# A change to a kernel

A Trainium2 kernel in Tile for eight cores. Each change is traced through the code before it is run; then its result is given, and at the end why.

## The inputs

From the reference program:

~~~python
D_MODEL = 1024
BATCH = 1
SEQ = 2048
DEPTH = 1
MIX_WIDTH = D_MODEL
ATTN_HEAD_DIM = 64
ATTN_WIDTH = MIX_WIDTH // 2
ATTN_HEADS = ATTN_WIDTH // ATTN_HEAD_DIM
ATTN_KV_HEADS = ATTN_HEADS // 4
ATTN_KV_WIDTH = ATTN_KV_HEADS * ATTN_HEAD_DIM
WINDOW = 128
ATTN_BLOCK = 128
HGRN_KEY_DIM = 128
HGRN_WIDTH = MIX_WIDTH - ATTN_WIDTH
HGRN_HEADS = HGRN_WIDTH // HGRN_KEY_DIM
HGRN_VAL_DIM = HGRN_WIDTH // HGRN_HEADS
HGRN_KEY_WIDTH = HGRN_HEADS * HGRN_KEY_DIM
CHUNK = 64
IN_SPLITS = (ATTN_WIDTH, ATTN_KV_WIDTH, ATTN_KV_WIDTH, HGRN_KEY_WIDTH, HGRN_KEY_WIDTH, HGRN_WIDTH, HGRN_WIDTH)
IN_COLS = sum(IN_SPLITS)
IN_OFFSETS = tuple(int(s) for s in np.cumsum(IN_SPLITS)[:-1])
D_FF = ((8 * D_MODEL) // 3 + 255) // 256 * 256
CONV_WIDTH = 3
N_MOD = 6
EPS = 1e-6
kernel_name = "hymba_style_swa_sink_hgrn2_convffn_adaln"
_drawn_inputs = setup_float32
def setup_float32(seed: int = 0) -> dict:
    key = jax.random.key(0)
    ks = jax.random.split(key, 18)
    f32 = jnp.float32
    def normal(k, shape, scale):
        return jax.random.normal(k, shape, f32) * scale
    def gain(k, shape):
        return 1.0 + 0.05 * jax.random.normal(k, shape, f32)
    return {
        "x": normal(ks[0], (BATCH, SEQ, D_MODEL), 1.0),
        "c": normal(ks[1], (BATCH, D_MODEL), 1.0),
        "ada_w": normal(ks[2], (DEPTH, D_MODEL, N_MOD * D_MODEL), 0.5 * D_MODEL ** -0.5),
        "ada_b": normal(ks[3], (DEPTH, N_MOD * D_MODEL), 0.02),
        "mix_norm_g": gain(ks[4], (DEPTH, D_MODEL)),
        "w_in": normal(ks[5], (DEPTH, D_MODEL, IN_COLS), D_MODEL ** -0.5),
        "b_in": normal(ks[6], (DEPTH, IN_COLS), 0.02),
        "attn_sinks": normal(ks[7], (DEPTH, ATTN_HEADS), 0.5),
        "attn_out_g": gain(ks[8], (DEPTH, ATTN_WIDTH)),
        "hgrn_lb_logits": normal(ks[9], (DEPTH + 1, HGRN_KEY_WIDTH), 0.5),
        "hgrn_out_g": gain(ks[10], (DEPTH, HGRN_WIDTH)),
        "w_out": normal(ks[11], (DEPTH, MIX_WIDTH, D_MODEL), MIX_WIDTH ** -0.5),
        "ffn_norm_g": gain(ks[12], (DEPTH, D_MODEL)),
        "w_up": normal(ks[13], (DEPTH, D_MODEL, 2 * D_FF), D_MODEL ** -0.5),
        "conv_w": normal(ks[14], (DEPTH, CONV_WIDTH, D_FF), CONV_WIDTH ** -0.5),
        "conv_b": normal(ks[15], (DEPTH, D_FF), 0.02),
        "w_down": normal(ks[16], (DEPTH, D_FF, D_MODEL), D_FF ** -0.5),
        "final_norm_g": gain(ks[17], (D_MODEL,)),
    }
def setup_float32(seed=0):
    import zlib
    import numpy as np
    out = dict(_drawn_inputs(seed))
    spreads = {}
    factors = {'mix_norm_g': 4.266,
     'b_in': 4.078,
     'attn_sinks': 200.0,
     'attn_out_g': 25.741,
     'hgrn_lb_logits': 8.0,
     'hgrn_out_g': 7.74,
     'ffn_norm_g': 4.108,
     'conv_b': 26.143}
    for name, (base, spread) in spreads.items():
        noise = np.random.default_rng([zlib.crc32(name.encode()), seed]).standard_normal(out[name].shape)
        drawn = base * np.exp(spread * noise) if base else spread * noise
        out[name] = __import__('jax').numpy.asarray(drawn.astype(out[name].dtype))
    for name, factor in factors.items():
        out[name] = (out[name] * factor).astype(out[name].dtype)
    return out
def setup_inputs():
    return {k: jnp.asarray(v).astype(jnp.bfloat16) for k, v in setup_float32(0).items()}
~~~

## The kernel

This version passes the check below. Parts that the changes do not touch are left out, as marked.

~~~python
import numpy as np
import concourse.bass as bass
import concourse.tile as tile
from concourse import mybir
from concourse.libnrt import PhysicalAddress, get_dma_mask_from_physical, logical_to_physical_core_id
A = mybir.AluOpType
AF = mybir.ActivationFunctionType
AX = mybir.AxisListType
BF = mybir.dt.bfloat16
F32 = mybir.dt.float32
U8 = mybir.dt.uint8
EPS = 1e-6
ALL = [list(range(8))]
# ... lines 14 to 16 left out
def _tables():
# ... lines 18 to 40 left out
    rb = np.zeros((8, 128, 128), np.float32)
# ... lines 42 to 48 left out
def kernel(tc, ins, outs):
# ... lines 50 to 54 left out
    rb_d = nc.inline_tensor(rb_np, name="rank_bf")
    x, out = ins["x"], outs[0]
    V, S, P, T, Q = nc.vector, nc.scalar, nc.gpsimd, nc.tensor, nc.sync
    def mm(o, l, r, st, sp, **k):
        return T.matmul(o, lhsT=l, rhs=r, start=st, stop=sp, **k)
    def dep(inst, on, sync=True):
        tc.add_manual_dep(inst.ins, on.ins.name, mybir.DependencyInfo(
            mybir.DependencyClass.Sync if sync else mybir.DependencyClass.NoSync, mybir.DependencyReason.DATA))
    with tc.sbuf_pool(name="main", bufs=1) as mp, tc.sbuf_pool(name="wts", bufs=9) as wp, \
# ... lines 64 to 68 left out
        def ps(tag, shape, dt=F32):
            return pp.tile(shape, dt, name="ps_" + tag, tag=tag)
        cb = mt([128, 1024], BF, "cb")
        ident, triT, pat, ones, perm = (cb[:, a:b] for a, b in ((0, 128), (128, 256), (256, 768), (768, 896), (896, 1024)))
        masks = mt([128, 576], U8, "masks")
        rt = mt([128, 16], F32, "rt")
        rb = mt([128, 128], BF, "rb")
        stA = mt([128, 128], BF, "stA")
        stB = mt([128, 128], BF, "stB")
        vA = mt([128, 102], F32, "vA")
        vB = mt([128, 88], F32, "vB")
        Gf = mt([128, 8], F32, "Gf")
        modT = mt([128, 48], F32, "modT")
        xs = mt([128, 3, 1024], BF, "xs")
        x1 = mt([128, 2, 1024], BF, "x1")
        fg = mt([128, 1024], BF, "fg")
        gbm = mt([128, 1024], BF, "gbm")
        gbf = mt([128, 1024], BF, "gbf")
        h2T = mt([128, 8, 258], BF, "h2T")
        vT = mt([128, 22, 256], BF, "vT")
        ccol = mt([128, 1], BF, "ccol")
        scol = mt([128, 1], BF, "scol")
        mym = mt([128, 16], F32, "mym")
        mym2 = mt([128, 36], F32, "mym2")
# ... lines 93 to 97 left out
        def rstd(o, ss, n):
            V.tensor_scalar(out=o, in0=ss, scalar1=1.0 / n, scalar2=EPS, op0=A.mult, op1=A.add)
            P.tensor_tensor(out=o, in0=o, in1=nhalf[:, 0:o.shape[1]], op=A.pow)
        loads = []
        def load(o, i):
            d = Q.dma_start(out=o, in_=i)
            if len(loads) >= 3:
                dep(d, loads[-3])
            loads.append(d)
            return d
        def load_w(wt, src):
            load(wt[:, 0:4, 0:src.shape[2]], src[:, 0:4, :])
            load(wt[:, 4:8, 0:src.shape[2]], src[:, 4:8, :])
        ada = ins["ada_w"][0]
        with tc.sbuf_pool(name="p1", bufs=1) as p1:
            def t1(shape, dt, name, **k):
                return p1.tile(shape, dt, name=name, **k)
            w_ada1 = wtile("w_ada1")[:].rearrange("p a b -> p (a b)")[:, 0:2048]
            S.dma_start(out=ccol[:], in_=ins["c"].rearrange("o p -> p o"))
            Q.dma_start(out=w_ada1, in_=ada[:, 0:2048])
            S.dma_start(out=cb[:], in_=cb_d[:, :])
            pid = Q.partition_id()
            xb = x[0].rearrange("(b p) d -> b p d", p=128)
            Q.dma_start(out=xs[:, 1:3, :], in_=xb[bass.ds(pid * 2, 2)].rearrange("b p d -> p b d"))
            Q.dma_start(out=xs[:, 0, :], in_=xb[bass.ds((pid * 2 + 15) % 16, 1)].rearrange("b p d -> p (b d)"))
            P.memset(stA[:], 0.0)
            P.memset(stB[:], 0.0)
            rows = lambda ap, c=128: ap.rearrange("o (r c) -> (o r) c", c=c)
            P.dma_start(out=stA[0:48, :], in_=rows(ins["ada_b"]))
# ... lines 127 to 132 stand in the diff
            P.memset(nhalf[:], -0.5)
            W1 = 2 * 257 + 1
            d1 = t1([128, W1], BF, "d1")
            V.memset(d1[:], 0.0)
            for j in range(3):
                V.memset(d1[:, 257 * j:257 * j + 1], 1.0)
            zw = t1([128, 512], BF, "zw")
            V.memset(zw[:], 0.0)
            def warm(n):
                for _ in range(n):
                    pw = ps("att", [128, 512])
                    mm(pw[:], zw[:, 0:128], zw[:], True, True)
            warm(8)
            S.activation(scol[:], ccol[:], AF.Silu)
            pm = ps("mm", [128, 48])
            for j in range(16):
                mm(pm[:, j:j + 1], w_ada1[:, j * 128:(j + 1) * 128], scol[:], True, True)
            gate0 = V.tensor_copy(mym[:], pm[:, 0:16])
            with tc.collective(replica_groups=ALL, shared_outs=[ev1[:]], sems=1) as cc:
# ... lines 152 to 161 stand in the diff
                    for hf in range(2):
                        d = load(w[n][:, :, hf * 256:hf * 256 + 256], win[:, :, c0 + hf * 256:c0 + hf * 256 + 256])
                        dep(d, gate0)
                else:
                    load_w(w[n], win[:, :, c0:c0 + cn])
                if n == "q":
# ... lines 168 to 180 stand in the diff
            for n in range(2):
                wt = wtile("w_out%d" % n)
                load_w(wt, wo[:, :, n * 512:(n + 1) * 512])
                wout.append(wt)
            load(stB[0:66, :], ins["conv_w"].rearrange("o t (r c) -> (o t r) c", c=128))
            load(stB[66:88, :], rows(ins["conv_b"]))
            load(fg[:], ins["final_norm_g"].rearrange("(o d) -> o d", o=1).to_broadcast([128, 1024]))
            wup = ins["w_up"][0].rearrange("(k p) c -> p k c", p=128)
            wdn = ins["w_down"][0].rearrange("(k p) c -> p k c", p=128)
            def load_up(base, nm):
                l = []
                for gi in range(6):
                    wt = wtile("w_%s%d" % (nm, gi))
                    n = 512 if gi < 5 else 256
                    load_w(wt, wup[:, :, base + gi * 512:base + gi * 512 + n])
                    l.append(wt)
                return l
            wv = load_up(2816, "v")
            Fp, Fv, tots, kraw, Ks, qraw, Qs, score = [], [], [], [], [], [], [], []
            for g in range(2):
                f = t1([128, W1], F32, "Fp%d" % g)
                V.memset(f[:], 0.0)
                Fp.append(f)
                Fv.append(f[:, 0:514].rearrange("p (h t) -> p h t", t=257)[:, :, 1:257])
# ... lines 205 to 207 left out
            def junkt():
                return t1([128, 1024], BF, "junk", bufs=2)
# ... lines 210 to 225 left out
            pst = ps("tp", [128, 128], BF)
# ... lines 227 to 234 left out
            hT = t1([128, 8, 384], BF, "hT")
            for kk in range(8):
                tp = ps(("tp", "lev", "att", "mm")[kk % 4], [128, 384])
# ... lines 238 to 252 left out
            own = slice(128, 384)
            def projT(wt, c0, src, o):
                for kk in range(8):
                    m = mm(o, wt[:, kk, c0:c0 + 128], hT[:, kk, src], kk == 0, kk == 7)
                return m
            with tc.manual_schedule(engines={mybir.EngineType.PE}):
                for g in range(2):
                    pf = ps("mm", [128, 2, 256])
# ... lines 261 to 274 left out
                mineS = t1([128, 584], BF, "mineS")
                evS = t1([128, 8, 584], BF, "evS")
                KST = t1([128, 2, 4, 128], BF, "KST")
                Dm = mym2[:, 32:36]
                vi = t1([128, 2, 512], BF, "vi")
                def qproj(g):
                    pq = ps("mm", [128, 2, 256])
                    qr = t1([128, 2, 256], BF, "qraw%d" % g)
                    for h2 in range(2):
                        h = g * 2 + h2
                        lastq = projT(w["q"], h * 128, own, pq[:, h2, :])
                    for h2 in range(2):
                        h = g * 2 + h2
                        S.activation(qr[:, h2, :], pq[:, h2, :], AF.Silu, bias=b_in(6 + h))
                    qraw.append(qr)
                    qs = t1([128, 2, 256], BF, "Qs%d" % g)
                    V.tensor_tensor(out=qs[:], in0=qr[:], in1=Fv[g], op=A.mult)
                    Qs.append(qs)
                    return lastq
                for g in range(2):
                    tl = [Fv[g]]
                    n = 128
                    for l in range(7):
                        pv = tl[-1].rearrange("p h (b two) -> p h b two", two=2)
                        dst = t1([128, 2, n], F32, "tot%d_%d" % (g, l))[:]
                        V.tensor_tensor(out=dst, in0=pv[:, :, :, 0], in1=pv[:, :, :, 1], op=A.mult)
                        tl.append(dst)
                        n //= 2
# ... lines 303 to 308 stand in the diff
                vd = t1([128, 2, 128], BF, "vd")
                sg = t1([128, 2, 512], BF, "sg")
                qaT = t1([128, 4, 256], BF, "qaT")
# ... lines 312 to 326 stand in the diff
                        if kk == 3:
                            yield
                    S.activation(kT[:], pka[:], AF.Identity, bias=b_in(4))
                    yield
                    pva = ps("mm", [128, 3, 128])
                    for i in range(3):
                        for kk in range(8):
                            mm(pva[:, i, :], hT[:, kk, i * 128:(i + 1) * 128], w["kv"][:, kk, 128:256], kk == 0, False)
                        mm(pva[:, i, :], ones[0:1, :], brow[:, 1024:1152], False, True)
                        if i == 1:
                            yield
                    S.copy(va[:], pva[:])
                    P.tensor_tensor(out=vd[:], in0=va[:, 1:3, :], in1=va[:, 0:2, :], op=A.subtract)
                    pk2 = ps("mm", [128, 384])
# ... lines 341 to 357 stand in the diff
                            mm(pg[:], hT[:, kk, 128 + b * 128:256 + b * 128], w["g"][:, kk, :], kk == 0, False)
                            if kk == 3:
                                yield
                        mm(pg[:], ones[0:1, :], brow[:, 512:1024], False, True)
                        tg = t1([128, 512], BF, "tg1", bufs=2)
                        S.activation(tg[:], pg[:], AF.Tanh, scale=0.5)
                        V.scalar_tensor_tensor(out=sg[:, b, :], in0=tg[:], scalar=1.0, in1=pg[:], op0=A.add, op1=A.mult)
                        yield
                filler = fill()
                def fl(n=1):
                    for _ in range(n):
                        next(filler, None)
                scX = t1([128, 4, 128], BF, "scX")
                def lev_diag(g):
                    pl = ps("lev", [128, 4, 128])
                    for h2 in range(2):
                        for b in range(2):
                            mm(pl[:, h2 * 2 + b, :], kraw[g][:, h2, b * 128:(b + 1) * 128], qraw[g][:, h2, b * 128:(b + 1) * 128], True, True)
                    V.copy_predicated(score[g][:], masks[:, 0:128].unsqueeze(1).to_broadcast([128, 4, 128]), pl[:])
                anchors = []
                def lev_step(l, g):
                    B = 1 << l
                    nb = 256 // (2 * B)
                    qv = Qs[g][:].rearrange("p h (n two b) -> p h n two b", two=2, b=B)
                    kv = Ks[g][:].rearrange("p h (n two b) -> p h n two b", two=2, b=B)
                    if l < 7:
                        hn = 64 // B
                        pl = ps("lev", [128, 4, 64])
# ... lines 386 to 398 left out
                        pl = ps("lev", [128, 2, 128])
# ... lines 400 to 409 left out
                mixT = t1([128, 8, 256], BF, "mixT")
# ... lines 411 to 418 left out
                def att_scores(b, cp):
# ... lines 420 to 438 left out
                def att_t(b):
                    d = A_[b]
                    pe, den, es, nm = d["pe"], d["den"], d["es"], d["nm"]
                    V.tensor_tensor(out=es[:], in0=sinkf[:], in1=nm[:], op=A.add)
                    S.activation(es[:], es[:], AF.Exp)
                    ptp = ps("tp", [128, 8, 128], BF)
                    for h in range(8):
                        T.transpose(ptp[:, h, :], pe[:, h, :], ident)
                    d["pT"] = pT = t1([128, 8, 128], BF, "pT", bufs=2)
                    d["pTc"] = pTc = t1([128, 8, 128], BF, "pTc", bufs=2)
                    S.copy(pT[:], ptp[:])
                    V.tensor_tensor(out=pTc[:], in0=pT[:], in1=triT.unsqueeze(1).to_broadcast([128, 8, 128]), op=A.mult)
                    V.tensor_tensor(out=den[:], in0=den[:], in1=es[:], op=A.add)
                    V.reciprocal(den[:], den[:])
                def att_pv(b):
                    d = A_[b]
                    pT, pTc, den = d["pT"], d["pTc"], d["den"]
                    po = ps("tp", [128, 8, 64])
                    for h in range(8):
                        kvh = h // 4
                        mm(po[:, h, :], pT[:, h, :], va[:, b, kvh * 64:kvh * 64 + 64], True, False)
                        mm(po[:, h, :], pTc[:, h, :], vd[:, b, kvh * 64:kvh * 64 + 64], False, True)
                    d["at"] = at = t1([128, 512], BF, "at", bufs=2)
                    V.tensor_tensor(out=at[:].rearrange("p (h d) -> p h d", d=64), in0=po[:], in1=den[:].unsqueeze(2).to_broadcast([128, 8, 64]), op=A.mult)
                    ssa = t1([128, 1], F32, "ssa", bufs=2)
                    S.activation(junkt()[:, 0:512], at[:], AF.Square, accum_out=ssa[:])
                    rstd(ssa[:], ssa[:], 512)
                    d["dga"] = dga = t1([128, 128], BF, "dga", bufs=2)
                    V.tensor_scalar(out=dga[:], in0=ident, scalar1=ssa[:], scalar2=None, op0=A.mult)
                def att_out(b):
                    d = A_[b]
                    pt = ps("tp", [128, 4, 128])
# ... lines 471 to 474 left out
                O_ = [dict(), dict()]
                def hg_o(b):
                    po = ps("att", [128, 4, 128])
                    for h in range(4):
                        mm(po[:, h, :], score[h // 2][:, (h % 2) * 2 + b, :], vi[:, b, h * 128:(h + 1) * 128], h == 0, False, skip_group_check=True)
                        if b == 1:
                            mm(po[:, h, :], scX[:, h, :], vi[:, 0, h * 128:(h + 1) * 128], False, False, skip_group_check=True)
                    for h in range(4):
                        mm(po[:, h, :], Qs[h // 2][:, h % 2, b * 128:(b + 1) * 128], Sin[:, h, :], False, h == 3, skip_group_check=True)
                    ssr = t1([128, 4], F32, "ssr", bufs=2)
                    for h in range(4):
                        S.activation(junkt()[:, 0:128], po[:, h, :], AF.Square, accum_out=ssr[:, h:h + 1])
                    rstd(ssr[:], ssr[:], 128)
                    rc = t1([128, 4, 128], BF, "rc", bufs=2)
                    for h in range(4):
                        V.scalar_tensor_tensor(out=rc[:, h, :], in0=po[:, h, :], scalar=ssr[:, h:h + 1], in1=sg[:, b, h * 128:(h + 1) * 128], op0=A.mult, op1=A.mult)
                    O_[b]["rc"] = rc
                def hg_t(b):
                    rc = O_[b]["rc"]
                    pt = ps("tp", [128, 4, 128], BF)
                    for h in range(4):
                        T.transpose(pt[:, h, :], rc[:, h, :], ident)
                    for h in range(4):
                        if h < 2:
                            S.activation(mixT[:, 4 + h, b * 128:(b + 1) * 128], pt[:, h, :], AF.Copy, scale=vA[:, 90 + h:91 + h])
                    V.tensor_tensor(out=mixT[:, 6:8, b * 128:(b + 1) * 128], in0=pt[:, 2:4, :], in1=vA[:, 92:94].unsqueeze(2).to_broadcast([128, 2, 128]), op=A.mult)
                def oprojA(b, n):
                    po = O_[b][n] = ps("lev" if b else "mm", [128, 512])
                    for kk in range(4):
                        mm(po[:], mixT[:, kk, b * 128:(b + 1) * 128], wout[n][:, kk, :], kk == 0, False)
                def oprojB(b, n):
                    if n == 0:
                        O_[b]["ss1"] = t1([128, 2], F32, "ss1", bufs=2)
                    ss1 = O_[b]["ss1"]
                    cs = slice(n * 512, n * 512 + 512)
                    po = O_[b][n]
                    for kk in range(4, 8):
                        mm(po[:], mixT[:, kk, b * 128:(b + 1) * 128], wout[n][:, kk, :], False, kk == 7)
                    mg = t1([128, 512], BF, "mg", bufs=2)
                    V.tensor_tensor(out=mg[:], in0=po[:], in1=gbm[:, cs], op=A.mult)
                    V.tensor_tensor(out=x1[:, b, cs], in0=mg[:], in1=xs[:, 1 + b, cs], op=A.add)
                    S.activation(junkt()[:, 0:512], x1[:, b, cs], AF.Square, accum_out=ss1[:, n:n + 1])
                    if n == 1:
                        rs1 = t1([128, 1], F32, "rs1", bufs=2)
                        V.tensor_tensor(out=rs1[:], in0=ss1[:, 0:1], in1=ss1[:, 1:2], op=A.add)
                        rstd(rs1[:], rs1[:], 1024)
                        O_[b]["dg1"] = dg1 = t1([128, 128], BF, "dg1", bufs=2)
                        V.tensor_scalar(out=dg1[:], in0=ident, scalar1=rs1[:], scalar2=None, op0=A.mult)
                def h2_t(b):
                    dg1 = O_[b]["dg1"]
                    for hf in range(2):
                        tp = ps("tp", [128, 4, 128])
                        for u in range(4):
                            kk = hf * 4 + u
                            mm(tp[:, u, :], x1[:, b, kk * 128:(kk + 1) * 128], dg1[:], True, True)
                        for u in range(4):
                            kk = hf * 4 + u
                            dst = h2T[:, kk, 2 + b * 128:130 + b * 128]
                            if hf:
                                S.activation(dst, tp[:, u, :], AF.Identity, bias=modT[:, 24 + kk:25 + kk], scale=Gf[:, kk:kk + 1])
                            else:
                                V.tensor_scalar(out=dst, in0=tp[:, u, :], scalar1=Gf[:, kk:kk + 1], scalar2=modT[:, 24 + kk:25 + kk], op0=A.mult, op1=A.add)
                def vgrp(b, jq):
                    nj = 4 if jq < 5 else 2
                    pv = ps("mm", [128, 4, 128])
                    for u in range(nj):
                        for kk in range(8):
                            mm(pv[:, u, :], wv[jq][:, kk, u * 128:u * 128 + 128], h2T[:, kk, 2 + b * 128:130 + b * 128], kk == 0, kk == 7)
                    dst = vT[:, jq * 4:jq * 4 + nj, b * 128:(b + 1) * 128]
                    if jq % 2:
                        S.copy(dst, pv[:, 0:nj, :])
                    else:
                        V.tensor_copy(dst, pv[:, 0:nj, :])
                lev_diag(0)
# ... lines 549 to 554 stand in the diff
                    V.tensor_tensor_scan(out=e[:, 0:514][:, ::-1], data0=Fp[g][:, 1:515][:, ::-1], data1=d1[:, 1:515][:, ::-1], initial=0.0, op0=A.mult, op1=A.add)
                    ke = t1([128, 2, 256], BF, "KE%d" % g)
# ... lines 557 to 581 stand in the diff
                    for b in range(2):
                        mm(pS[:, h, :], KST[:, b, h, :], vi[:, b, h * 128:(h + 1) * 128], b == 0, b == 1)
# ... lines 584 to 606 stand in the diff
                V.tensor_tensor(out=modT[:, 16:48], in0=modT[:, 16:48], in1=vA[:, 16:48], op=A.add)
                V.scalar_tensor_tensor(out=Gf[:], in0=modT[:, 32:40], scalar=1.0, in1=vA[:, 56:64], op0=A.add, op1=A.mult)
                mtb = t1([128, 48], BF, "mtb")
                V.tensor_copy(mtb[:, 16:48], modT[:, 16:48])
                V.tensor_copy(mtb[:, 0:16], modT[:, 0:16])
                pst = ps("tp", [128, 128], BF)
# ... lines 613 to 625 stand in the diff
                P.memset(z1[:], 0.0)
                for j in range(5):
                    P.memset(z1[:, 8 * j:8 * j + 1], 1.0)
                Zv = Z[:, 0:32].rearrange("p (h j) -> p h j", j=8)[:, :, 1:8]
                Zj = Zv.rearrange("p h j -> p j h")
                V.scalar_tensor_tensor(out=Zj, in0=es2[:, 1:8, 32:36], scalar=-1.0, in1=rt[:, 1:8].unsqueeze(2).to_broadcast([128, 7, 4]), op0=A.add, op1=A.mult)
                V.tensor_scalar(out=Zv, in0=Zv, scalar1=1.0, scalar2=None, op0=A.add)
# ... lines 633 to 644 stand in the diff
                dgs = []
                for n in range(28):
                    dg = t1([128, 128], BF, "dgs", bufs=20)
                    wc = Ws[:, n // 7 * 8 + n % 7:n // 7 * 8 + n % 7 + 1]
                    if n % 4 == 2:
                        P.tensor_scalar(out=dg[:], in0=ident, scalar1=wc, scalar2=None, op0=A.mult)
                    elif n % 4 == 0:
                        S.activation(dg[:], ident, AF.Copy, scale=wc)
                    else:
                        V.tensor_scalar(out=dg[:], in0=ident, scalar1=wc, scalar2=None, op0=A.mult)
                    dgs.append(dg)
                for gt, c0 in ((gbm, 16),):
                    for q in range(2):
                        pgb = ps("lev", [128, 4, 128])
                        for u in range(4):
# ... lines 660 to 667 stand in the diff
                    for j in range(7):
                        mm(pSi[:, h, :], dgs[h * 7 + j][:], evS[:, j, h * 128:(h + 1) * 128], j == 0, j == 6)
# ... lines 670 to 676 stand in the diff
                hg_t(0)
                att_out(1)
                oprojB(0, 0)
                oprojB(0, 1)
                hg_t(1)
                oprojA(1, 0)
                oprojA(1, 1)
                h2_t(0)
                oprojB(1, 0)
                oprojB(1, 1)
                for gt, c0 in ((gbf, 40),):
                    for q in range(2):
                        pgb = ps("lev", [128, 4, 128])
                        for u in range(4):
                            r = c0 + q * 4 + u
                            mm(pgb[:, u, :], ident[0:48, r:r + 1].to_broadcast([48, 128]), modR[:], True, True)
                        (V.tensor_copy if q else S.copy)(gt[:, q * 512:(q + 1) * 512], pgb[:].rearrange("p a b -> p (a b)"))
                for jq in range(2):
                    vgrp(0, jq)
                h2_t(1)
                V.tensor_copy(hl[:].rearrange("p (k t) -> p k t", t=2), h2T[:, :, 256:258])
                with tc.collective(replica_groups=ALL, shared_outs=[evH[:]], sems=1) as cc:
                    inc = cc.remote_dma_broadcast_einops(evH[:], hl[:], remote_sem=cc.sems[0], repeat="R p f -> S p R f")
                    cc.wait_inc(cc.sems[0], inc, acquire=[evH[:]])
# ... lines 701 to 708 left out
        with tc.sbuf_pool(name="p2", bufs=1, reuse_waits="tile") as p2:
# ... lines 710 to 719 left out
            NP = 4
# ... lines 721 to 726 left out
                pu = ps("att" if j % 2 else "lev", [128, 258])
# ... lines 728 to 738 left out
            for b in range(2):
                ss2 = p2.tile([128, 2], F32, name="ss2", bufs=2)
                for n in range(2):
                    po = ps("tp", [128, 512])
                    for j in range(22):
                        mm(po[:], aT[:, j, b * 128:(b + 1) * 128], wd[j // 4][:, j % 4, n * 512:(n + 1) * 512], j == 0, j == 21)
                    cs = slice(n * 512, n * 512 + 512)
# ... lines 746 to 756 left out
                with tc.collective(replica_groups=ALL, shared_outs=rv + ([evF[:]] if b == 0 else []), sems=NP + 1 - b) as cc:
                    for arm in tc.SwitchCoreId([mybir.EngineType.Pool], n=128):
# ... lines 759 to 761 left out
                        cc.wait_entry_barrier(synchronizes=rv)
                        if rk != 0:
                            m = get_dma_mask_from_physical(int(arm) % 128, tgt)
                            for i in range(NP):
                                cc.remote_dma(recv[b][i][:, rk, :], ob[b][:, i * W:(i + 1) * W], remote_sem=cc.sems[i], pid=tp_.pnc, routing_id=tp_.rid, dma_engine_mask=m)
                            if b == 0:
                                inc = cc.remote_dma_broadcast_einops(evF[:], hl[:], remote_sem=cc.sems[NP], repeat="R p f -> S p R f")
                                cc.wait_inc(cc.sems[NP], inc, acquire=[evF[:]])
                        else:
# ... lines 771 to 774 left out
                            if b == 0:
                                inc = cc.remote_dma_broadcast_einops(evF[:], hl[:], remote_sem=cc.sems[NP], repeat="R p f -> S p R f")
                                cc.wait_inc(cc.sems[NP], inc, acquire=[evF[:]])
                            for i in range(NP):
                                P.tensor_copy(recv[b][i][:, 0, :], ob[b][:, i * W:(i + 1) * W])
                                cc.wait_inc(cc.sems[i], tot, acquire=[recv[b][i][:]])
                for i in range(NP):
                    Q.dma_start(out=outv[b][:, :, i * W:(i + 1) * W], in_=recv[b][i][:])
~~~

## The check

Each version is built for the chip and then run in the instruction-level simulator with its race detector on. The run must end, and the outputs must be finite and agree with the reference within bounds. A version can fail by a data race, a semaphore race, a deadlock, NaN or inf, wrong values, a read of memory that it has not written, or a refusal by the build. The simulator fills memory that was never written with NaN and refuses most reads of bytes that still belong to an earlier tile. Tile gives a tile its slot at its first write; tiles of one tag take their slots in the order in which the code first writes them, while other ready work may be reordered; a deadlock over slots is found when the kernel is built.

## Change 1, to the kernel above

~~~diff
--- before.py
+++ after.py
@@ -127,6 +127,8 @@
             P.dma_start(out=stA[48:56, :], in_=rows(ins["mix_norm_g"]))
             P.dma_start(out=stA[94:102, :], in_=rows(ins["hgrn_lb_logits"]))
             S.dma_start(out=stA[64:86, :], in_=rows(ins["b_in"]))
+            sink = t1([128, 8], BF, "sink")
+            brow = t1([1, 1152], BF, "brow")
             P.dma_start(out=stA[56:64, :], in_=rows(ins["ffn_norm_g"]))
             P.dma_start(out=stA[86:90, :], in_=rows(ins["attn_out_g"]))
             P.dma_start(out=stA[90:94, :], in_=rows(ins["hgrn_out_g"]))
@@ -152,10 +154,8 @@
                 inc = cc.remote_dma_broadcast_einops(ev1[:], mym[:], remote_sem=cc.sems[0], repeat="R p f -> S p R f")
                 cc.wait_inc(cc.sems[0], inc, acquire=[ev1[:]])
             win = ins["w_in"][0].rearrange("(k p) c -> p k c", p=128)
-            wcols = {"f": (1280, 512), "q": (768, 512), "i": (1792, 512), "kv": (512, 256), "qa": (0, 512), "g": (2304, 512)}
+            wcols = {"f": (1280, 512), "q": (768, 512), "kv": (512, 256), "qa": (0, 512), "i": (1792, 512), "g": (2304, 512)}
             w = {}
-            sink = t1([128, 8], BF, "sink")
-            brow = t1([1, 1152], BF, "brow")
             for n, (c0, cn) in wcols.items():
                 w[n] = wtile("w_" + n)
                 if n == "f":
@@ -168,13 +168,13 @@
                     load(masks[:], masks_d[:, :])
                     load(brow[:, 0:1024], ins["b_in"][:, 1792:2816])
                     load(brow[:, 1024:1152], ins["b_in"][:, 640:768])
+                if n == "kv":
+                    load(sink[:], ins["attn_sinks"][:, :].to_broadcast([128, 8]))
+                    load(rb[:], rb_d[bass.ds(pid, 1)].rearrange("a p f -> p (a f)"))
                 if n == "i":
                     w_ada2 = wtile("w_ada2")[:].rearrange("p a b -> p (a b)")
                     load(w_ada2[:, 0:2048], ada[:, 2048:4096])
                     load(w_ada2[:, 2048:4096], ada[:, 4096:6144])
-                if n == "qa":
-                    load(rb[:], rb_d[bass.ds(pid, 1)].rearrange("a p f -> p (a f)"))
-                    load(sink[:], ins["attn_sinks"][:, :].to_broadcast([128, 8]))
             load(rt[:], rt_d[bass.ds(pid, 1)].rearrange("a p f -> p (a f)"))
             wout = []
             wo = ins["w_out"][0].rearrange("(k p) c -> p k c", p=128)
@@ -303,6 +303,9 @@
                     tots.append(tl)
                 qproj(0)
                 qproj(1)
+                ex0 = t1([128, 1], F32, "ex0")
+                S.activation(ex0[:], qraw[1][:, 1, 255:256], AF.Tanh)
+                S.activation(ex0[:], ex0[:], AF.Exp)
                 kT = t1([128, 384], BF, "kT")
                 kT2 = t1([128, 384], BF, "kT2")
                 va = t1([128, 3, 128], BF, "va")
@@ -312,15 +315,6 @@
                 bq = t1([128, 4], F32, "bq")
                 P.tensor_scalar(out=bq[:], in0=vA[:, 64:68], scalar1=0.125, scalar2=None, op0=A.mult)
                 def fill():
-                    for b in range(2):
-                        pi = ps("mm", [128, 512])
-                        for kk in range(8):
-                            mm(pi[:], hT[:, kk, 128 + b * 128:256 + b * 128], w["i"][:, kk, :], kk == 0, False)
-                            if kk == 3:
-                                yield
-                        mm(pi[:], ones[0:1, :], brow[:, 0:512], False, True)
-                        S.copy(vi[:, b, :], pi[:])
-                        yield
                     pka = ps("mm", [128, 384])
                     for kk in range(8):
                         mm(pka[:], w["kv"][:, kk, 0:128], hT[:, kk, :], kk == 0, kk == 7)
@@ -341,17 +335,35 @@
                     mm(pk2[:], perm, kT[:], True, True)
                     S.copy(kT2[:], pk2[:])
                     yield
-                    for g in range(2):
-                        pq = ps("mm", [128, 2, 256])
-                        for h2 in range(2):
-                            ch = g * 2 + h2
-                            projT(w["qa"], ch * 128, own, pq[:, h2, :])
-                            if h2 == 0:
+                    pq = ps("mm", [128, 2, 256])
+                    for h2 in range(2):
+                        ch = 0 + h2
+                        projT(w["qa"], ch * 128, own, pq[:, h2, :])
+                        if h2 == 0:
+                            yield
+                    for h2 in range(2):
+                        ch = 0 + h2
+                        S.activation(qaT[:, ch, :], pq[:, h2, :], AF.Identity, bias=bq[:, ch:ch + 1], scale=0.125)
+                    yield
+                    for b in range(2):
+                        pi = ps("mm", [128, 512])
+                        for kk in range(8):
+                            mm(pi[:], hT[:, kk, 128 + b * 128:256 + b * 128], w["i"][:, kk, :], kk == 0, False)
+                            if kk == 3:
                                 yield
-                        for h2 in range(2):
-                            ch = g * 2 + h2
-                            S.activation(qaT[:, ch, :], pq[:, h2, :], AF.Identity, bias=bq[:, ch:ch + 1], scale=0.125)
+                        mm(pi[:], ones[0:1, :], brow[:, 0:512], False, True)
+                        S.copy(vi[:, b, :], pi[:])
                         yield
+                    pq = ps("mm", [128, 2, 256])
+                    for h2 in range(2):
+                        ch = 2 + h2
+                        projT(w["qa"], ch * 128, own, pq[:, h2, :])
+                        if h2 == 0:
+                            yield
+                    for h2 in range(2):
+                        ch = 2 + h2
+                        S.activation(qaT[:, ch, :], pq[:, h2, :], AF.Identity, bias=bq[:, ch:ch + 1], scale=0.125)
+                    yield
                     for b in range(2):
                         pg = ps("mm", [128, 512])
                         for kk in range(8):
@@ -549,6 +561,14 @@
                 fl()
                 lev_diag(1)
                 fl()
+                lev_step(0, 0)
+                fl()
+                lev_step(0, 1)
+                fl()
+                lev_step(1, 0)
+                fl()
+                lev_step(1, 1)
+                fl()
                 KE = []
                 for g in range(2):
                     e = t1([128, W1], F32, "E", bufs=2)
@@ -557,25 +577,30 @@
                     V.tensor_tensor(out=ke[:], in0=kraw[g][:], in1=e[:, 0:514].rearrange("p (h t) -> p h t", t=257)[:, :, 1:257], op=A.mult)
                     V.tensor_copy(mym2[:, 32 + g * 2:34 + g * 2].unsqueeze(2), e[:, 0:514].rearrange("p (h t) -> p h t", t=257)[:, :, 0:1])
                     KE.append(ke)
-                lev_step(0, 0)
-                fl()
-                lev_step(0, 1)
-                fl()
-                lev_step(1, 0)
+                lev_step(2, 0)
+                att_scores(0, 0)
+                fl()
+                lev_step(2, 1)
+                fl()
+                att_scores(1, 0)
+                lev_step(3, 0)
+                fl()
+                lev_step(3, 1)
+                fl()
                 pm2 = ps("mm", [128, 32])
                 for j in range(32):
                     m2 = mm(pm2[:, j:j + 1], w_ada2[:, j * 128:(j + 1) * 128], scol[:], True, True)
                 S.copy(mym2[:, 0:32], pm2[:])
                 V.tensor_copy(mineS[:, 512:548], mym2[:])
                 V.tensor_tensor(out=mineS[:, 548:584], in0=mym2[:], in1=mineS[:, 512:548], op=A.subtract)
-                lev_step(1, 1)
+                lev_step(4, 0)
                 pk = ps("tp", [128, 2, 4, 128], BF)
                 for h in range(4):
                     for b in range(2):
                         T.transpose(pk[:, b, h, :], KE[h // 2][:, h % 2, b * 128:(b + 1) * 128], ident)
                 V.tensor_copy(KST[:], pk[:])
                 fl()
-                lev_step(2, 0)
+                lev_step(4, 1)
                 fl()
                 pS = ps("tp", [128, 4, 128])
                 for h in range(4):
@@ -584,23 +609,22 @@
                 S.copy(mineS[:, 0:512], pS[:].rearrange("p h v -> p (h v)"))
                 with tc.collective(replica_groups=ALL, shared_outs=[evS[:]], sems=1) as cc:
                     inc = cc.remote_dma_broadcast_einops(evS[:], mineS[:], remote_sem=cc.sems[0], repeat="R p f -> S p R f")
-                    lev_step(2, 1)
+                    lev_step(5, 0)
+                    att_scores(0, 1)
                     fl()
-                    lev_step(3, 0)
+                    lev_step(5, 1)
                     fl()
-                    lev_step(3, 1)
+                    att_scores(1, 1)
+                    lev_step(6, 0)
                     fl()
+                    lev_step(6, 1)
+                    att_t(0)
+                    fl()
+                    lev_step(7, 0)
+                    lev_step(7, 1)
                     cc.wait_inc(cc.sems[0], inc, acquire=[evS[:]])
-                fl()
-                lev_step(4, 0)
-                fl()
-                lev_step(4, 1)
-                fl()
-                att_scores(0, 0)
-                lev_step(5, 0)
-                fl()
-                lev_step(5, 1)
-                att_scores(1, 0)
+                att_pv(0)
+                att_t(1)
                 es2 = t1([128, 8, 36], F32, "es2")
                 V.tensor_tensor(out=es2[:], in0=evS[:, :, 512:548], in1=evS[:, :, 548:584], op=A.add)
                 V.tensor_reduce(modT[:, 16:48], es2[:, :, 0:32].rearrange("p r c -> p c r"), AX.X, A.add)
@@ -613,13 +637,6 @@
                 T.transpose(pst[0:48, :], mtb[:], ident)
                 modR = t1([48, 128], BF, "modR")
                 S.copy(modR[:], pst[0:48, :])
-                lev_step(6, 0)
-                fl()
-                lev_step(6, 1)
-                att_scores(0, 1)
-                fl()
-                lev_step(7, 0)
-                lev_step(7, 1)
                 Z = t1([128, 33], F32, "Z")
                 z1 = t1([128, 33], F32, "z1")
                 P.memset(Z[:], 0.0)
@@ -633,12 +650,6 @@
                 Ws = t1([128, 32], F32, "Ws")
                 V.tensor_tensor_scan(out=Ws[:, ::-1], data0=Z[:, 1:33][:, ::-1], data1=z1[:, 1:33][:, ::-1], initial=0.0, op0=A.mult, op1=A.add)
                 V.tensor_tensor(out=Ws[:].rearrange("p (h j) -> p h j", j=8), in0=Ws[:].rearrange("p (h j) -> p h j", j=8), in1=rt[:, 0:8].unsqueeze(1).to_broadcast([128, 4, 8]), op=A.mult)
-                fl()
-                att_scores(1, 1)
-                fl()
-                att_t(0)
-                fl()
-                fl()
                 pst = ps("tp", [128, 128], BF)
                 T.transpose(pst[:, 0:88], stB[0:88, :], ident[0:88, 0:88])
                 S.copy(vB[:], pst[:, 0:88])
@@ -660,8 +671,7 @@
                             r = c0 + q * 4 + u
                             mm(pgb[:, u, :], ident[0:48, r:r + 1].to_broadcast([48, 128]), modR[:], True, True)
                         (V.tensor_copy if q else S.copy)(gt[:, q * 512:(q + 1) * 512], pgb[:].rearrange("p a b -> p (a b)"))
-                att_pv(0)
-                att_t(1)
+                att_pv(1)
                 pSi = ps("lev", [128, 4, 128])
                 Sin = t1([128, 4, 128], BF, "Sin")
                 for h in range(4):
@@ -670,7 +680,6 @@
                 S.copy(Sin[:], pSi[:])
                 hg_o(0)
                 att_out(0)
-                att_pv(1)
                 hg_o(1)
                 oprojA(0, 0)
                 oprojA(0, 1)
~~~

### Trace

1. Diff, in order.
   - `sink` and `brow` (pool p1) are declared before the `stA` loads.
   - `wcols` becomes f, q, kv, qa, i, g. The `sink`/`rb` loads move from the qa branch to the kv branch.
   - New `ex0` [128,1] F32, with Tanh then Exp on ScalarE.
   - `fill()` is reordered: kv work, qa chunks 0-1, i, qa chunks 2-3, g. PSUM tag "mm".
   - `lev_step` 0 and 1 move before the KE loop. Steps 2-3 and `att_scores(0,0)`, `(1,0)` move before `pm2`.
   - Step 4 surrounds `pk`. Steps 5-7, the remaining scores and `att_t(0)` move inside the evS collective. `att_pv(0)` and `att_t(1)` follow its wait.
   - Later copies of these calls and the last `fl()` calls are removed. `att_pv(1)` moves before `pSi`.

2. Does `fill` still write everything before its readers? Numbering the new yields by hand:
   - 1 pka half, 2 `kT`, 3 pva i==1, 4 `va`/`vd`/`kT2`.
   - 5 pq half, 6 `qaT[:,0:2]`.
   - 7 pi half, 8 `vi[:,0]`, 9 half, 10 `vi[:,1]`.
   - 11 half, 12 `qaT[:,2:4]`.
   - 13 half, 14 `sg[:,0]`, 15 half, 16 `sg[:,1]`.

3. Numbering the `fl()` calls:
   - 1 and 2 stand around `lev_diag(1)`. 3-6 follow steps (0,0), (0,1), (1,0), (1,1).
   - Then `lev_step(2,0)` and `att_scores(0,0)` run with 6 done. 7, `lev_step(2,1)`, 8, `att_scores(1,0)`.
   - 9, 10 follow (3,0), (3,1), then `pm2`.
   - 11 follows the `KST` copy, 12 follows (4,1), then `pS`.
   - In the collective: (5,0), `att_scores(0,1)`, 13, (5,1), 14, `att_scores(1,1)`, (6,0), 15, (6,1), `att_t(0)`, 16, (7,0), (7,1).
   
   That makes 16 calls for 16 yields, so the removed calls starve nothing.

4. Readers against these numbers. `pS` reads `vi[:, b, ...]`; both halves are written by call 10 and it runs after 12. `att_pv(0)` reads `va` and `vd`, written at 4. `hg_o` reads `sg`, complete at 16. `att_scores(.,0)` runs after 6, with `kT`, `kT2` and `qaT[:,0:2]` present. `att_scores(.,1)` runs after 12, with all of `qaT`.

5. Could `att_scores(0,0)` read `qaT` chunk 2 or 3, which are unwritten until call 12? Its body is left out. `att_pv` uses `kvh = h // 4`. A projection chunk of 128 columns holds two heads of 64, so chunks 0-1 carry heads 0-3, one kv head. A split of heads by `cp` into those halves fits, but the printed lines do not settle it. It stays a residual risk, not a finding.

6. `att_t(b)` needs all of `pe`, `den`, `nm`. `att_t(0)` follows `att_scores(0,0)` and `(0,1)`; `att_t(1)` follows `(1,0)` and `(1,1)`. `att_pv(0)` follows `att_t(0)`, which writes `pT`, `pTc` and the reciprocal of `den`. `att_pv(1)` follows `att_t(1)`. `pT`, `pTc`, `at`, `ssa`, `dga` have `bufs=2`, enough for b=0 and b=1 together. `sinkf` depends on `sink`, whose load is traced in the kv branch, far earlier.

7. KE now comes after steps 0 and 1. Does a step change what KE reads? KE reads `kraw[g]` and `Fp[g]`. `lev_step` takes `Qs[g]` and `Ks[g]`. `qproj` shows that the Q pair is two tiles (`qraw%d`, `Qs%d`). The line filling `Ks` is left out. `lev_diag` reads `kraw` and `qraw` while steps read the other two lists, so separate storage is the printed structure. For F, `tots` entries above 0 are separate tiles and entry 0 is a view of `Fp`; nothing printed writes it after `qproj`. The order of levels within each g is kept, so the `score` updates and final `Qs` keep their order.

8. `mym2` and `mineS`. KE writes `mym2[:, 32:36]`, `S.copy(mym2[:, 0:32], pm2[:])` writes the rest, and then `V.tensor_copy(mineS[:, 512:548], mym2[:])` reads 36 columns. KE still precedes `pm2`. `mineS[:, 0:512]` is copied from `pS` before the broadcast. The payload is fully written.

9. Weight slots, nine. First writes: ada1, f, q, kv, qa, i, ada2, g, w_out0; then w_out1 as the tenth needs ada1 freed, and the sixteen `pm` matmuls free it. wv0 needs f freed, wv1 q, wv2 kv (fill 4), wv3-wv5 the releases of i (10), ada2 (`pm2`, after 10) and qa (12). Can a wv load block a load these releases need? Every f, q, kv, qa, i, g, ada2, `brow`, `masks`, `rb`, `rt`, `stB` load is written before wv0, and `dep(d, loads[-3])` points only backwards. No cycle closes. The f loads wait on `gate0`, which needs only ada1 and `scol`.

10. "mm" PSUM tiles across yields. Open ones lie between odd and even calls. `pm2` comes after 10, with none open. `att_scores` calls fall after 6, 8, 12 and 14, also with none open; the old order had one after 13 with a `pg` open, so there is less pressure. The two `oprojA(0, n)` tiles come after the generator's last tile.

11. "tp" order from `pk` on, of the tiles whose allocation is printed: `pk`, `pS`, ptp(0), po(0), ptp(1), pst (mtb), pst (stB), po(1), then `att_out`. Each is emptied by a ScalarE or VectorE op that needs no later PE instruction: `KST`, `mineS`, `pT`, `at`, `modR`, `vB`. For po(0), `at` also needs `den`, from `es` and Exp, already traced. Among these tiles manual PE order therefore closes no loop.

12. `dgs` has 20 slots for 28 tiles. Tile 21 waits for `pSi` matmuls, and PE reaches these after `pgb` and `att_pv(1)`. `att_pv(1)` needs `pT` and `vd`, traced before `dgs`, where formerly `att_t(1)` was traced after them. The dependency shrinks. po(1) need not be drained before `pSi`, which uses tag "lev".

13. Work inside the collective. `att_t(0)`, the scores and steps 5-7 touch neither `evS` nor `mineS`, as far as printed. The first `evS` reader is the `es2` add, after `cc.wait_inc(..., acquire=[evS[:]])`. One semaphore and one increment remain, so wait and count are unchanged.

14. `ex0`: `qraw[1]` is appended by `qproj(1)` just above. Column 255 of half 1 is written by its Silu. Tanh bounds the value and Exp then gives at most e. ScalarE SBUF to SBUF with fp32 output is legal. The in-place read-after-write is on a tracked tile, so its wait is generated. Nobody reads it. Four bytes of payload make no real space change, and the total cannot be formed.

15. `brow` [1,1152] and `sink` keep shapes and names; their first writers are loads in the q and kv branches. `brow[:, 0:512]` is read in the i part after the q-branch load. `pid` is set before the `rb` load.

16. Same-bank PSUM accesses: each tile fills its own bank, and reads follow matmuls through tracked dependencies. No new pair of live tiles shares a bank. Arithmetic per tile is unchanged, so values should match the earlier version.

17. Weighing. No step gives a certain fault. The riskiest new access is the read of `qaT` by `att_scores(0, 0)` while chunks 2-3 are unwritten. The chunk 0-1 `S.activation(qaT[:, ch, :], ...)` before yield 6 closes it if `cp` selects the chunk pair. Next is KE reading `kraw` after two levels. The forecast is a pass, with a read of unwritten data as the main alternative.

Verdict before the run: it passes the check (chance of passing: 84 in 100).

### Result

The version passed the check.

## Why change 1 passed

A near version read memory that it had not written, or went out of bounds:

~~~text
concourse.bass_interp.WorkerFailure: Worker process crashed during simulation: 2 (exit code 1)
Worker 2 raised RuntimeError: Attempt to read data for sbuf tensor mineS_446 (id: 80) accessed memory that's uninitialized
~~~

From that version to this one:

~~~diff
--- before.py
+++ after.py
@@ -558,122 +558,4 @@
                     else:
                         V.tensor_copy(dst, pv[:, 0:nj, :])
-                O_ = [dict(), dict()]
-                def hg_o(b):
-                    po = ps("att", [128, 4, 128])
-                    for h in range(4):
-                        mm(po[:, h, :], score[h // 2][:, (h % 2) * 2 + b, :], vi[:, b, h * 128:(h + 1) * 128], h == 0, False, skip_group_check=True)
-                        if b == 1:
-                            mm(po[:, h, :], scX[:, h, :], vi[:, 0, h * 128:(h + 1) * 128], False, False, skip_group_check=True)
-                    for h in range(4):
-                        mm(po[:, h, :], Qs[h // 2][:, h % 2, b * 128:(b + 1) * 128], Sin[:, h, :], False, h == 3, skip_group_check=True)
-                    ssr = t1([128, 4], F32, "ssr", bufs=2)
-                    for h in range(4):
-                        S.activation(junkt()[:, 0:128], po[:, h, :], AF.Square, accum_out=ssr[:, h:h + 1])
-                    rstd(ssr[:], ssr[:], 128)
-                    rc = t1([128, 4, 128], BF, "rc", bufs=2)
-                    for h in range(4):
-                        V.scalar_tensor_tensor(out=rc[:, h, :], in0=po[:, h, :], scalar=ssr[:, h:h + 1], in1=sg[:, b, h * 128:(h + 1) * 128], op0=A.mult, op1=A.mult)
-                    O_[b]["rc"] = rc
-                def hg_t(b):
-                    rc = O_[b]["rc"]
-                    pt = ps("tp", [128, 4, 128], BF)
-                    for h in range(4):
-                        T.transpose(pt[:, h, :], rc[:, h, :], ident)
-                    for h in range(4):
-                        if h < 2:
-                            S.activation(mixT[:, 4 + h, b * 128:(b + 1) * 128], pt[:, h, :], AF.Copy, scale=vA[:, 90 + h:91 + h])
-                    V.tensor_tensor(out=mixT[:, 6:8, b * 128:(b + 1) * 128], in0=pt[:, 2:4, :], in1=vA[:, 92:94].unsqueeze(2).to_broadcast([128, 2, 128]), op=A.mult)
-                def oprojA(b, n):
-                    po = O_[b][n] = ps("lev" if b else "mm", [128, 512])
-                    for kk in range(4):
-                        mm(po[:], mixT[:, kk, b * 128:(b + 1) * 128], wout[n][:, kk, :], kk == 0, False)
-                def oprojB(b, n):
-                    if n == 0:
-                        O_[b]["ss1"] = t1([128, 2], F32, "ss1", bufs=2)
-                    ss1 = O_[b]["ss1"]
-                    cs = slice(n * 512, n * 512 + 512)
-                    po = O_[b][n]
-                    for kk in range(4, 8):
-                        mm(po[:], mixT[:, kk, b * 128:(b + 1) * 128], wout[n][:, kk, :], False, kk == 7)
-                    mg = t1([128, 512], BF, "mg", bufs=2)
-                    V.tensor_tensor(out=mg[:], in0=po[:], in1=gbm[:, cs], op=A.mult)
-                    V.tensor_tensor(out=x1[:, b, cs], in0=mg[:], in1=xs[:, 1 + b, cs], op=A.add)
-                    S.activation(junkt()[:, 0:512], x1[:, b, cs], AF.Square, accum_out=ss1[:, n:n + 1])
-                    if n == 1:
-                        rs1 = t1([128, 1], F32, "rs1", bufs=2)
-                        V.tensor_tensor(out=rs1[:], in0=ss1[:, 0:1], in1=ss1[:, 1:2], op=A.add)
-                        rstd(rs1[:], rs1[:], 1024)
-                        O_[b]["dg1"] = dg1 = t1([128, 128], BF, "dg1", bufs=2)
-                        V.tensor_scalar(out=dg1[:], in0=ident, scalar1=rs1[:], scalar2=None, op0=A.mult)
-                def h2_t(b):
-                    dg1 = O_[b]["dg1"]
-                    for hf in range(2):
-                        tp = ps("tp", [128, 4, 128])
-                        for u in range(4):
-                            kk = hf * 4 + u
-                            mm(tp[:, u, :], x1[:, b, kk * 128:(kk + 1) * 128], dg1[:], True, True)
-                        for u in range(4):
-                            kk = hf * 4 + u
-                            dst = h2T[:, kk, 2 + b * 128:130 + b * 128]
-                            if hf:
-                                S.activation(dst, tp[:, u, :], AF.Identity, bias=modT[:, 24 + kk:25 + kk], scale=Gf[:, kk:kk + 1])
-                            else:
-                                V.tensor_scalar(out=dst, in0=tp[:, u, :], scalar1=Gf[:, kk:kk + 1], scalar2=modT[:, 24 + kk:25 + kk], op0=A.mult, op1=A.add)
-                def vgrp(b, jq):
-                    nj = 4 if jq < 5 else 2
-                    pv = ps("mm", [128, 4, 128])
-                    for u in range(nj):
-                        for kk in range(8):
-                            mm(pv[:, u, :], wv[jq][:, kk, u * 128:u * 128 + 128], h2T[:, kk, 2 + b * 128:130 + b * 128], kk == 0, kk == 7)
-                    dst = vT[:, jq * 4:jq * 4 + nj, b * 128:(b + 1) * 128]
-                    if jq % 2:
-                        S.copy(dst, pv[:, 0:nj, :])
-                    else:
-                        V.tensor_copy(dst, pv[:, 0:nj, :])
-                lev_diag(0)
-                fl()
-                lev_diag(1)
-                fl()
-                lev_step(0, 0)
-                fl()
-                lev_step(0, 1)
-                fl()
-                lev_step(1, 0)
-                lev_step(1, 1)
-                fl()
-                lev_step(2, 0)
-                fl()
-                with tc.collective(replica_groups=ALL, shared_outs=[evS[:]], sems=1) as cc:
-                    inc = cc.remote_dma_broadcast_einops(evS[:], mineS[:], remote_sem=cc.sems[0], repeat="R p f -> S p R f")
-                    lev_step(2, 1)
-                    fl()
-                    lev_step(3, 0)
-                    fl()
-                    lev_step(3, 1)
-                    fl()
-                    cc.wait_inc(cc.sems[0], inc, acquire=[evS[:]])
-                fl()
-                lev_step(4, 0)
-                fl()
-                lev_step(4, 1)
-                fl()
-                att_scores(0, 0)
-                lev_step(5, 0)
-                fl()
-                lev_step(5, 1)
-                att_scores(1, 0)
-                lev_step(6, 0)
-                fl()
-                lev_step(6, 1)
-                att_scores(0, 1)
-                fl()
-                lev_step(7, 0)
-                lev_step(7, 1)
-                fl()
-                att_scores(1, 1)
-                fl()
-                att_t(0)
-                fl()
-                fl()
                 lev_diag(0)
                 fl()
~~~

The riskiest point is the payload of the state broadcast. Change 1 rearranges nearly everything around it: KE, `pm2`, `pk` and `pS` now stand among later levels. All 584 columns of `mineS` are still written ahead of the send. `V.tensor_copy(mineS[:, 512:548], mym2[:])` and the subtract into `mineS[:, 548:584]` follow `pm2`. `S.copy(mineS[:, 0:512], pS[:]...)` stands immediately before the collective. The columns add up: 512 + 36 + 36 = 584.

The near version carried an extra schedule block ahead of the real `lev_diag(0)`. That block had its own `remote_dma_broadcast_einops(evS[:], mineS[:], ...)`, but no KE, `pm2`, `pS` or any write of `mineS`. Worker 2's message names exactly that tensor, "accessed memory that's uninitialized". Deleting the block leaves one broadcast, placed after the three writes.

The deciding rule comes from the stated check and the message: a `repeat=` broadcast like this one reads its source, and bytes never written are refused. Tile orders a read after writes already traced; it cannot supply a write that comes later in the code.

On the receiving side, `cc.wait_inc(..., acquire=[evS[:]])` holds no engine, so the added level and attention work runs on. The first printed reader of `evS`, the `es2` add, comes after it and waits.

On a chip. No chip run of this version is shown, and a pass in the simulator leaves that open.

The trace in hindsight. One detail of step 1 is false, without effect: `sink` and `brow` are declared among the `stA` loads, after the loads of `stA[0:48]`, `stA[48:56]`, `stA[94:102]` and `stA[64:86]`, not before them all. The printed lines contradict no other step. Step 8 decided it: all of `mineS` is written before the broadcast. Recounting steps 2 and 3 gives 16 yields and 16 `fl()` calls, with `vi` complete at 10 and `qaT` at 12, so `pS` and the second scores read written data. Step 9's nine first writes also recount.

Step 5's doubt about `cp` rested on a left-out body, as did step 7's separate `Ks`; the pass settles both for reads of unwritten data and for values. Step 12 considered only `dgs` and `po(1)`. The two `pgb` tiles and `pSi` also share "lev", whose slot count is not printed; the build found no deadlock there.

To carry over. When a change reorders a hand-scheduled section around a collective, check that every column of the send buffer has its writer earlier in the code than each broadcast of it, and recount the generator's yields against its calls for every buffer it fills.
